# A change to a kernel

A Trainium2 kernel in Tile for eight cores. Each change is traced through the code before it is run; then its result is given, and at the end why.

## The inputs

From the reference program:

~~~python
D_MODEL = 1024
BATCH = 1
SEQ = 512
DEPTH = 1
N_META = 16
ATT_HEADS = 8
ATT_KV_HEADS = 2
ATT_HEAD_DIM = 64
ATT_REP = ATT_HEADS // ATT_KV_HEADS
WINDOW = 128
BLOCK = 128
GLA_HEADS = 4
GLA_DK = 64
GLA_DV = 128
GLA_RANK = 16
GLA_TAU = 16.0
GLA_CHUNK = 64
N_DIR = 2
ATT_WIDTH = ATT_HEADS * ATT_HEAD_DIM
ATT_KV_WIDTH = ATT_KV_HEADS * ATT_HEAD_DIM
GLA_QK_WIDTH = GLA_HEADS * GLA_DK
GLA_WIDTH = GLA_HEADS * GLA_DV
MIX_WIDTH = ATT_WIDTH + GLA_WIDTH
PROJ_WIDTHS = (ATT_WIDTH, ATT_KV_WIDTH, ATT_KV_WIDTH, GLA_QK_WIDTH, GLA_QK_WIDTH, GLA_WIDTH, GLA_WIDTH, N_DIR * GLA_RANK)
IN_WIDTH = sum(PROJ_WIDTHS)
SPLIT_POINTS = tuple(int(v) for v in np.cumsum(PROJ_WIDTHS)[:-1])
D_FF = 2816
LN_EPS = 1e-5
DN_ALPHA = (2.0 * DEPTH) ** 0.25
DN_BETA = (8.0 * DEPTH) ** -0.25
kernel_name = "hymba_swa_gla_macaron_deepnorm_encoder"
_drawn_inputs = setup_float32
def setup_float32(seed: int = 0) -> dict:
    key = jax.random.key(0)
    ks = jax.random.split(key, 24)
    nrm = jax.random.normal
    f32 = jnp.float32
    def gain(k, shape):
        return 1.0 + 0.02 * nrm(k, shape, f32)
    def small(k, shape, s=0.02):
        return s * nrm(k, shape, f32)
    return {
        'x': nrm(ks[0], (BATCH, SEQ, D_MODEL), f32),
        'meta_tokens': nrm(ks[1], (N_META, D_MODEL), f32),
        'ln_in_g': gain(ks[2], (D_MODEL,)),
        'ln_in_b': small(ks[3], (D_MODEL,)),
        'ffn1_ln_g': gain(ks[4], (DEPTH, D_MODEL)),
        'ffn1_ln_b': small(ks[5], (DEPTH, D_MODEL)),
        'ffn1_w_gate': nrm(ks[6], (DEPTH, D_MODEL, D_FF), f32) * D_MODEL ** -0.5,
        'ffn1_w_up': nrm(ks[7], (DEPTH, D_MODEL, D_FF), f32) * D_MODEL ** -0.5,
        'ffn1_w_down': nrm(ks[8], (DEPTH, D_FF, D_MODEL), f32) * (D_FF ** -0.5 * DN_BETA),
        'w_in': nrm(ks[9], (DEPTH, D_MODEL, IN_WIDTH), f32) * D_MODEL ** -0.5,
        'attn_sink': small(ks[10], (DEPTH, ATT_HEADS), 0.5),
        'gla_gate_w2': nrm(ks[11], (DEPTH, N_DIR, GLA_RANK, GLA_QK_WIDTH), f32) * GLA_RANK ** -0.5,
        'gla_gate_b': small(ks[12], (DEPTH, N_DIR, GLA_QK_WIDTH), 0.1),
        'gla_norm_g': gain(ks[13], (DEPTH, GLA_DV)),
        'w_out': nrm(ks[14], (DEPTH, MIX_WIDTH, D_MODEL), f32) * (MIX_WIDTH ** -0.5 * DN_BETA),
        'mix_ln_g': gain(ks[15], (DEPTH, D_MODEL)),
        'mix_ln_b': small(ks[16], (DEPTH, D_MODEL)),
        'ffn2_w_gate': nrm(ks[17], (DEPTH, D_MODEL, D_FF), f32) * D_MODEL ** -0.5,
        'ffn2_w_up': nrm(ks[18], (DEPTH, D_MODEL, D_FF), f32) * D_MODEL ** -0.5,
        'ffn2_w_down': nrm(ks[19], (DEPTH, D_FF, D_MODEL), f32) * (D_FF ** -0.5 * DN_BETA),
        'ffn2_ln_g': gain(ks[20], (DEPTH, D_MODEL)),
        'ffn2_ln_b': small(ks[21], (DEPTH, D_MODEL)),
    }
def setup_float32(seed=0):
    import zlib
    import numpy as np
    out = dict(_drawn_inputs(seed))
    spreads = {}
    factors = {'attn_sink': 25.626,
     'gla_gate_b': 6.229,
     'gla_norm_g': 23.912,
     'mix_ln_g': 2.828,
     'mix_ln_b': 2.817,
     'ffn2_ln_g': 8.71,
     'ffn2_ln_b': 8.111}
    for name, (base, spread) in spreads.items():
        noise = np.random.default_rng([zlib.crc32(name.encode()), seed]).standard_normal(out[name].shape)
        drawn = base * np.exp(spread * noise) if base else spread * noise
        out[name] = __import__('jax').numpy.asarray(drawn.astype(out[name].dtype))
    for name, factor in factors.items():
        out[name] = (out[name] * factor).astype(out[name].dtype)
    return out
def setup_inputs():
    return {k: jnp.asarray(v).astype(jnp.bfloat16) for k, v in setup_float32(0).items()}
~~~

## The kernel

This version passes the check below. Parts that the changes do not touch are left out, as marked.

~~~python
import ml_dtypes
import numpy as np
import concourse.bass as bass
from concourse import mybir
BF = mybir.dt.bfloat16
F32 = mybir.dt.float32
U16 = mybir.dt.uint16
ACT = mybir.ActivationFunctionType
ALU = mybir.AluOpType
AX = mybir.AxisListType
ALL = ("core_a", "core_b", "hbm")
G = [list(range(8))]
D, DT, FF = 1024, 8, 352
MT = [(0, 128), (128, 128), (256, 96)]
ALPHA = float(2.0 ** 0.25)
EPS = 1e-5
CL = 1024.0
NEG = -30000.0
BW = 401
# ... lines 20 to 32 left out
def _consts():
    bf = ml_dtypes.bfloat16
    s = np.arange(128)
    ident = np.eye(128)
    ones = np.ones((128, 128)) / 1024.0
    ones2 = np.ones((128, 128)) / 128.0
    le = (s[:, None] <= s[None, :]).astype(np.float64)
    mid = (s <= 63).astype(np.float64)[:, None]
    tf = np.concatenate([le - mid, mid, 1.0 - mid], axis=1)
    ge = (s[:, None] >= s[None, :]).astype(np.float64)
    midb = (s >= 64).astype(np.float64)[:, None]
    tb = np.concatenate([ge - midb, midb, 1.0 - midb], axis=1)
# ... lines 45 to 50 left out
    bias = np.zeros((8, 128, BW))
# ... lines 52 to 55 left out
def kernel(tc, ins, outs):
    nc = tc.nc
    cst_np, bias_np = _consts()
    cst_d = nc.inline_tensor(cst_np, name="cst")
    bias_d = nc.inline_tensor(bias_np, name="biasall")
    NCST = cst_np.shape[1]
    NH = (34, 32)
    ET = mybir.EngineType
    with tc.sbuf_pool(name="w", bufs=1) as wp, \
         tc.sbuf_pool(name="a", bufs=1) as ap, \
         tc.sbuf_pool(name="t", bufs=2) as tp, \
         tc.psum_pool(name="p", bufs=8) as pp, \
# ... lines 68 to 73 stand in the diff
        A2A = dict(rearrange="R p S f -> S p R f")
        gh0 = [ap.tile([128, 8, DT * n], BF, name="gh0%d" % i) for i, n in enumerate(NH)]
        rcv1 = [ap.tile([128, 8, DT * n], BF, name="rcv1%d" % i) for i, n in enumerate(NH)]
        gh1 = [ap.tile([128, 8, DT * n], BF, name="gh1%d" % i) for i, n in enumerate(NH)]
        mrecv = ap.tile([128, 8, 64], BF, name="mrecv")
        gh2 = [ap.tile([128, 8, DT * 32], BF, name="gh2%d" % i) for i in range(2)]
        rcv2 = [ap.tile([128, 8, DT * 32], BF, name="rcv2%d" % i) for i in range(2)]
        go = ap.tile([64, 8, D], BF, name="go")
        shared = [t[:] for t in gh0 + rcv1 + gh1 + [mrecv] + gh2 + rcv2] + [go[0:32], go[32:64]]
        with tc.collective(replica_groups=G, shared_outs=shared, sems=13) as cc:
            sems = list(cc.sems)
            def send(dst, src, **kw):
# ... lines 86 to 91 stand in the diff
            nc.sync.dma_start(out=xt[0:32, :], in_=x[0, bass.ds(pid * 32, 32), :])
            nc.sync.dma_start(out=xt[34:66, :], in_=x[0, bass.ds(pid * 32 + 256, 32), :])
            nc.scalar.dma_start(out=xt[32:34, :], in_=ins["meta_tokens"][:, :])
            cst = wp.tile([128, NCST], BF, name="cst_sb")
            nc.scalar.dma_start(out=cst[:], in_=cst_d[:, :])
            off = 0
            def take(n, rows=128):
                nonlocal off
                v = cst[0:rows, off:off + n]
                off += n
                return v
            ident = take(128)
            ones = take(128)
            ones2 = take(128)
            tf = take(130)
            tb = take(130)
            tm = take(16, 16)
            maskb = take(256)
# ... lines 110 to 121 stand in the diff
            gb = wp.tile([1, 128], BF, name="gb")
            nc.vector.memset(w2b[:], 0.0)
            def ffn_tiles(pre):
                return [wp.tile([128, DT, FF], BF, name=pre + "wg"),
                        wp.tile([128, DT, FF], BF, name=pre + "wu"),
                        wp.tile([128, 3, D], BF, name=pre + "wd")]
            w1 = ffn_tiles("ffn1")
            w2 = ffn_tiles("ffn2")
            def load_gu(eng, dst, src):
                eng.dma_start(out=dst[:], in_=src[0].rearrange("(kt p) f -> p kt f", p=128))
            def load_down(eng, dst, src):
                eng.dma_start(out=dst[:, 0:2, :], in_=src[0, 0:256, :].rearrange("(m p) d -> p m d", p=128))
# ... lines 134 to 150 stand in the diff
            wvx = wp.tile([128, DT, 256], BF, name="wvx")
            wgg = wp.tile([128, DT, 512], BF, name="wgg")
            wo = wp.tile([128, 8, D], BF, name="wo")
            bias = wp.tile([128, BW], BF, name="bias")
            hq = (pid // 2) * 64
            kvh = (pid // 4) * 64
            def gate_on(tile_ap, src_ap):
                nc.vector.tensor_copy(tile_ap, src_ap)
            def load_mix():
                nc.sync.dma_start(out=wvx[:, :, 0:64], in_=win[:, :, bass.ds(kvh + 640, 64)])
                nc.sync.dma_start(out=wvx[:, :, 64:128], in_=win[:, :, bass.ds(pid * 64 + 1280, 64)])
                nc.sync.dma_start(out=wa[:, :, 0:64], in_=win[:, :, bass.ds(pid * 64, 64)])
                nc.sync.dma_start(out=wa[:, :, 64:128], in_=win[:, :, bass.ds(kvh + 512, 64)])
                nc.sync.dma_start(out=wq[:, :, 0:64], in_=win[:, :, bass.ds(hq + 768, 64)])
                nc.sync.dma_start(out=wk[:, :, 0:64], in_=win[:, :, bass.ds(hq + 1024, 64)])
                nc.sync.dma_start(out=bias[:], in_=bias_d[bass.ds(pid * 128, 128), :])
                nc.sync.dma_start(out=bias[:, 400:401], in_=ins["attn_sink"][0:1, 0:1].to_broadcast([128, 1]))
                nc.gpsimd.tensor_copy(wq[:, :, 64:128], wq[:, :, 0:64])
# ... lines 169 to 178 stand in the diff
            def rsqrt_act(out, v, tag, bias=0.0):
# ... lines 180 to 245 stand in the diff
                for wt in w[0:2]:
                    p = ps([128, 8 * n])
                    for k in range(DT):
                        nc.tensor.matmul(p[0:ms, :], lhsT=wt[:, k, m0:m0 + ms], rhs=gath[:, :, k * n:k * n + n],
                                         start=(k == 0), stop=(k == DT - 1))
                    out.append(p)
                return out
            def gu_act(pgu, n, m, hid):
                ms = MT[m][1]
                sg = tp.tile([128, 8 * n], BF, name="sg", tag="sg")
                nc.scalar.activation(sg[0:ms, :], pgu[0][0:ms, :], ACT.Silu)
                nc.vector.tensor_tensor(hid[0:ms, m, :], sg[0:ms, :], pgu[1][0:ms, :], op=ALU.mult)
            def gu(w, gath, n, m, hid):
                gu_act(gu_pe(w, gath, n, m), n, m, hid)
            def down(w, hid, n, snd):
                for k in range(DT):
# ... lines 262 to 265 left out
                    dst = snd[:, :, k * n:k * n + n]
                    src = pd[:].rearrange("p (s j) -> p s j", j=n)
# ... lines 268 to 271 left out
            def reduce_half(recv, n, hown):
                N = DT * n
                uw = tp.tile([128, 2, DT, n], BF, name="uw", tag="uw")
# ... lines 275 to 277 left out
                nc.vector.tensor_tensor(c[:], a[:, 0:2, :], a[:, 2:4, :], op=ALU.add)
                e = ap.tile([128, N], BF, name="re", tag="re")
                nc.vector.tensor_tensor(e[:], c[:, 0, :], c[:, 1, :], op=ALU.add)
                nc.vector.scalar_tensor_tensor(flat(uw[:, 0]), hown, ALPHA, e[:], op0=ALU.mult, op1=ALU.add)
                return uw
            def ln_sq(uw):
                nc.scalar.activation(uw[:, 1], uw[:, 0], ACT.Square)
            def ln_stats(uw, n):
                st = ps([128, 2, n])
# ... lines 287 to 314 stand in the diff
            gate_on(wvx[0:1, 0, 0:1], hid[0][0:1, 0, 0:1])
            load_mix()
            for m in (1, 2):
# ... lines 318 to 323 stand in the diff
            ln_sq(uwA)
            gate_on(wgg[0:1, 0, 0:1], uwA[0:1, 0, 0, 0:1])
            load_wgg()
# ... lines 327 to 335 stand in the diff
            q_sb = ap.tile([128, 512], BF, name="q_sb")
            k_sb = ap.tile([128, 512], BF, name="k_sb")
            km_sb = ap.tile([64, 16], BF, name="km_sb")
            aq = ap.tile([64, 512], BF, name="aq")
            ak = ap.tile([64, 529], BF, name="ak")
            nc.vector.memset(ak[:, 528:529], 0.0)
            vsb = ap.tile([128, 4, 128], BF, name="vsb")
# ... lines 343 to 359 stand in the diff
            def logsig(xps, npart, shape, out):
                ab = tp.tile(shape, F32, name="ls_a%d" % len(shape))
                nc.scalar.activation(ab[0:npart], xps, ACT.Abs)
                nc.scalar.activation(ab[0:npart], ab[0:npart], ACT.Exp, scale=-1.0)
                nc.scalar.activation(ab[0:npart], ab[0:npart], ACT.Ln, bias=1.0)
                nc.vector.scalar_tensor_tensor(out, xps, 0.0, ab[0:npart], op0=ALU.min, op1=ALU.subtract)
            def proj(wt, hf):
                n = NH[hf]
                p = ps([128, 8 * n])
# ... lines 369 to 389 left out
            def att_qk(hf):
                pa = proj(wa, hf)
                nc.scalar.activation(real(aq[:], hf), pa[0:64, :, 0:32], ACT.Copy, scale=0.125)
# ... lines 393 to 395 left out
            def gla_qk(hf):
                pq = proj(wq, hf)
                nc.scalar.activation(real(q_sb[:], hf), pq[:, :, 0:32], ACT.Copy, scale=0.125)
                pk = proj(wk, hf)
                nc.scalar.activation(real(k_sb[:], hf), pk[:, :, 0:32], ACT.Copy)
# ... lines 401 to 421 stand in the diff
                ptk = ps([128, 2, 128], BF)
                for bl in range(2):
                    n = 2 * hf + bl
                    nc.tensor.transpose(ptk[:, bl, :], kt_[:, 128 * n:128 * n + 128], ident)
                for bl in range(2):
                    ts = slice(256 * hf + 128 * bl, 256 * hf + 128 * bl + 128)
                    nc.tensor.matmul(paf[:, bl, :], lhsT=kt_[0:64, ts], rhs=qt[0:64, ts], start=True, stop=True)
                    nc.tensor.matmul(pab[:, bl, :], lhsT=kt_[64:128, ts], rhs=qt[64:128, ts], start=True, stop=True)
                nc.vector.tensor_copy(ktT[:, 2 * hf:2 * hf + 2, :], ptk[:])
                nc.scalar.activation(at[:, 2 * hf:2 * hf + 2, :], paf[:], ACT.Copy)
                nc.vector.copy_predicated(at[:, 2 * hf:2 * hf + 2, :], maskb.bitcast(U16).rearrange("p (b t) -> p b t", t=128), pab[:])
            def tok_out(p0, n):
                hf = n // 2
                return msend[p0:p0 + 64, 4 * (n % 2):4 * (n % 2) + 4, hf, :]
            def att_scores(n):
                lo = max(0, 128 * (n - 1))
                hi = min(512, 128 * (n + 2))
                kw = hi - lo
                W = kw + 17
                sc = ps([128, BW])
                b0_ = 128 if n == 0 else 0
                nc.tensor.matmul(sc[:, 0:kw], lhsT=ident, rhs=bias[:, b0_:b0_ + kw], start=True, stop=False)
                qa = aq[:, 128 * n:128 * n + 128]
                nc.tensor.matmul(sc[:, 0:kw], lhsT=qa, rhs=ak[:, lo:hi], start=False, stop=True)
                nc.tensor.matmul(sc[:, kw:W], lhsT=ident, rhs=bias[:, 384:401], start=True, stop=False)
                nc.tensor.matmul(sc[:, kw:W], lhsT=qa, rhs=ak[:, 512:529], start=False, stop=True)
                return sc, lo, kw, W
            def att_soft(a):
                sc, lo, kw, W = a
                mx = tp.tile([128, 1], F32, name="mx")
                nc.vector.tensor_reduce(mx[:], sc[:, 0:W], axis=AX.X, op=ALU.max, negate=True)
                pr = tp.tile([128, BW], BF, name="pr")
                den = tp.tile([128, 1], F32, name="den")
                nc.scalar.activation(pr[:, 0:W], sc[:, 0:W], ACT.Exp, bias=mx[:], accum_out=den[:])
                rden = tp.tile([128, 1], F32, name="rden")
                nc.vector.reciprocal(rden[:], den[:])
                pn = tp.tile([128, BW], BF, name="pn")
                nc.vector.tensor_scalar(pn[:, 0:W - 1], pr[:, 0:W - 1], rden[:], None, op0=ALU.mult)
                return pn
            def att_out(n, a, pn):
                sc, lo, kw, W = a
                nb = kw // 128
                pt = ps([128, 4, 128], BF)
                for j in range(nb):
                    nc.tensor.transpose(pt[:, j, :], pn[:, 128 * j:128 * j + 128], ident)
                nc.tensor.transpose(pt[0:16, 3, :], pn[:, kw:kw + 16], ident)
                pT = tp.tile([128, 4, 128], BF, name="pT")
                nc.vector.tensor_copy(pT[:, 0:nb, :], pt[:, 0:nb, :])
                nc.scalar.activation(pT[0:16, 3, :], pt[0:16, 3, :], ACT.Copy)
                po = ps([128, 128])
                for j in range(nb):
# ... lines 473 to 483 stand in the diff
                nc.vector.tensor_copy(hcm[:, 4 * k:4 * k + 4, :].rearrange("p k (c j) -> p k c j", j=2),
                                      gh1[0][:, :, 136 * k:136 * k + 136].rearrange("p c (k j) -> p k c j", j=34)[:, :, :, 32:34])
            pxA = values(hcA)
            pm = ps([16, 256])
            for k in range(DT):
                nc.tensor.matmul(pm[:], lhsT=hcm[:, k, :], rhs=wvx[:, k, :], start=(k == 0), stop=(k == DT - 1))
                if k == 0:
                    nc.tensor.matmul(pm[:, 128:256], lhsT=onerow[:, 0:16], rhs=gb[:], start=False, stop=False)
            logsig(pxA[:, :, 128:256], 128, [128, 2, 128], lg[:, 0:2, :])
            nc.vector.tensor_copy(vsb[:, 0:2, :], pxA[:, :, 0:128])
            logsig(pm[:, 128:256], 16, [16, 128], lgm[:])
# ... lines 495 to 507 stand in the diff
            within(0)
            pcm = ps([64, 16])
            nc.tensor.matmul(pcm[:], lhsT=lgm[:, 0:64], rhs=tm, start=True, stop=True)
            em = tp.tile([64, 16], F32, name="em")
# ... lines 512 to 613 stand in the diff
            def finish_half(hf, h3):
                pf = ps([32, D], BF)
                for k in range(DT):
                    nc.tensor.transpose(pf[:, 128 * k:128 * k + 128], h3[:, k, :], ident)
                osb = ap.tile([32, D], BF, name="osb", tag="osb")
                nc.vector.tensor_copy(osb[:, 0:512], pf[:, 0:512])
                nc.scalar.activation(osb[:, 512:1024], pf[:, 512:1024], ACT.Copy)
                send(go[32 * hf:32 * hf + 32], osb[:], **GATHER)
                nc.sync.dma_start(out=outs[0][0, 256 * hf:256 * hf + 256, :].rearrange("(r j) d -> j r d", j=32), in_=go[32 * hf:32 * hf + 32])
            for m in range(3):
                gu(w2, gh2[0], 32, m, hid2[0])
            down(w2, hid2[0], 32, snd2[0])
            send(rcv2[0][:], snd2[0][:], **A2A)
            gu(w2, gh2[1], 32, 0, hid2[1])
            pg1 = gu_pe(w2, gh2[1], 32, 1)
            uwA = reduce_half(rcv2[0], 32, flat(h2[0][:]))
            ln_sq(uwA)
            gu_act(pg1, 32, 1, hid2[1])
# ... lines 632 to 639 stand in the diff
            finish_half(0, h3A)
            uwB = reduce_half(rcv2[1], 32, flat(h2[1][:]))
# ... lines 642 to 646 stand in the diff
~~~

## The check

Each version is built for the chip and then run in the instruction-level simulator with its race detector on. The run must end, and the outputs must be finite and agree with the reference within bounds. A version can fail by a data race, a semaphore race, a deadlock, NaN or inf, wrong values, a read of memory that it has not written, or a refusal by the build. The simulator fills memory that was never written with NaN and refuses most reads of bytes that still belong to an earlier tile. Tile gives a tile its slot at its first write; tiles of one tag take their slots in the order in which the code first writes them, while other ready work may be reordered; a deadlock over slots is found when the kernel is built.

## Change 1, to the kernel above

~~~diff
--- before.py
+++ after.py
@@ -68,6 +68,10 @@
          tc.manual_schedule(engines={ET.PE, ET.Activation, ET.DVE, ET.SP, ET.Pool}):
         def ps(shape, dtype=F32):
             return pp.tile(shape, dtype, tag="ps", name="ps")
+        def warm(reps):
+            p = ps([128, 512])
+            for _ in range(reps):
+                nc.tensor.matmul(p[:], lhsT=ident, rhs=cst[:, 0:512], start=True, stop=True)
         def flat(t):
             return t.rearrange("p a b -> p (a b)")
         GATHER = dict(repeat="R p f -> S p R f")
@@ -86,6 +90,7 @@
                 sem = sems.pop(0)
                 inc = cc.remote_dma_broadcast_einops(dst, src, remote_sem=sem, **kw)
                 cc.wait_inc(sem, inc, acquire=[dst])
+            nc.scalar.preload_act_table_set("natural_log_exp_and_others")
             pid = nc.sync.partition_id()
             x = ins["x"]
             xt = ap.tile([66, D], BF, name="xt", tag="xt")
@@ -110,12 +115,12 @@
             vec0 = wp.tile([16, 128], BF, name="vec0")
             vec1 = wp.tile([66, 128], BF, name="vec1")
             nc.vector.memset(vec1[:], 0.0)
-            def load_vec(dst, n):
+            def load_vec(eng, dst, n):
                 s = ins[n]
                 s = s[:] if len(s.shape) == 1 else s[0, :]
-                nc.scalar.dma_start(out=dst, in_=s.rearrange("(dt p) -> dt p", p=128))
-            load_vec(vec0[0:8, :], "ln_in_g")
-            load_vec(vec0[8:16, :], "ln_in_b")
+                eng.dma_start(out=dst, in_=s.rearrange("(dt p) -> dt p", p=128))
+            load_vec(nc.scalar, vec0[0:8, :], "ln_in_g")
+            load_vec(nc.scalar, vec0[8:16, :], "ln_in_b")
             win = ins["w_in"][0].rearrange("(kt p) c -> p kt c", p=128)
             wz = wp.tile([128, DT, 32], BF, name="wz")
             w2b = wp.tile([32, 128], BF, name="w2b")
@@ -134,17 +139,11 @@
                 eng.dma_start(out=dst[0:96, 2, :], in_=src[0, 256:352, :])
             load_gu(nc.scalar, w1[0], ins["ffn1_w_gate"])
             load_gu(nc.sync, w1[1], ins["ffn1_w_up"])
-            nc.scalar.dma_start(out=wz[:], in_=win[:, :, 2304:2336])
-            nc.scalar.dma_start(out=w2b[0:16, 0:64], in_=ins["gla_gate_w2"][0, 0, :, :])
-            nc.scalar.dma_start(out=w2b[16:32, 64:128], in_=ins["gla_gate_w2"][0, 1, :, :])
-            nc.scalar.dma_start(out=gb[0:1, :], in_=ins["gla_gate_b"][0:1, :, :].rearrange("o n k -> o (n k)"))
             load_down(nc.sync, w1[2], ins["ffn1_w_down"])
-            for i, n in enumerate(["ffn1_ln_g", "ffn1_ln_b", "mix_ln_g", "mix_ln_b", "ffn2_ln_g", "ffn2_ln_b"]):
-                load_vec(vec1[8 * i:8 * i + 8, :], n)
+            nc.gpsimd.dma_start(out=w2b[0:16, 0:64], in_=ins["gla_gate_w2"][0, 0, :, :])
+            nc.gpsimd.dma_start(out=w2b[16:32, 64:128], in_=ins["gla_gate_w2"][0, 1, :, :])
+            nc.gpsimd.dma_start(out=gb[0:1, :], in_=ins["gla_gate_b"][0:1, :, :].rearrange("o n k -> o (n k)"))
             ng = ins["gla_norm_g"]
-            nc.scalar.dma_start(out=vec1[64:65, 64:128], in_=ng[0:1, 0:64])
-            nc.scalar.dma_start(out=vec1[65:66, 64:128], in_=ng[0:1, 64:128])
-            nc.scalar.preload_act_table_set("silu_and_others")
             wq = wp.tile([128, DT, 128], BF, name="wq")
             wk = wp.tile([128, DT, 128], BF, name="wk")
             wa = wp.tile([128, DT, 128], BF, name="wa")
@@ -169,10 +168,9 @@
                 nc.gpsimd.tensor_copy(wk[:, :, 64:128], wk[:, :, 0:64])
             def load_wgg():
                 nc.sync.dma_start(out=wgg[:], in_=win[:, :, 1792:2304])
-            def load_wo():
+            def load_wo(i):
                 wout = ins["w_out"][0]
-                nc.sync.dma_start(out=wo[0:64, :, :], in_=wout[0:512, :].rearrange("(r p) d -> p r d", p=64))
-                nc.sync.dma_start(out=wo[64:128, :, :], in_=wout[512:1024, :].rearrange("(r p) d -> p r d", p=64))
+                nc.sync.dma_start(out=wo[64 * i:64 * i + 64, :, :], in_=wout[512 * i:512 * i + 512, :].rearrange("(r p) d -> p r d", p=64))
             I32 = mybir.dt.int32
             epsc = wp.tile([128, 1], F32, name="epsc")
             nc.vector.memset(epsc[:], EPS)
@@ -180,66 +178,67 @@
                 lnv = tp.tile(list(v.shape), F32, name=tag, tag=tag)
                 nc.scalar.activation(lnv[:], v, ACT.Ln, bias=bias)
                 nc.scalar.activation(out, lnv[:], ACT.Exp, scale=-0.5)
-            def rsqrt_newton(out, v, tag):
+            def rsqrt_newton(eng, out, v, tag):
                 y = tp.tile(list(v.shape), F32, name=tag + "y", tag=tag + "y")
-                nc.vector.tensor_scalar(y[:].bitcast(I32), v.bitcast(I32), -0.5, 1597463007.0, op0=ALU.mult, op1=ALU.add)
+                eng.tensor_scalar(y[:].bitcast(I32), v.bitcast(I32), -0.5, 1597463007.0, op0=ALU.mult, op1=ALU.add)
+                a = tp.tile(list(v.shape), F32, name=tag + "a", tag=tag + "a")
                 for it in range(2):
-                    a = tp.tile(list(v.shape), F32, name=tag + "a", tag=tag + "a")
-                    nc.vector.scalar_tensor_tensor(a[:], y[:], -0.5, y[:], op0=ALU.mult, op1=ALU.mult)
-                    b = tp.tile(list(v.shape), F32, name=tag + "b", tag=tag + "b")
-                    nc.vector.tensor_tensor(b[:], a[:], v, op=ALU.mult)
-                    if it == 1:
-                        nc.vector.scalar_tensor_tensor(out, b[:], 1.5, y[:], op0=ALU.add, op1=ALU.mult)
-                    else:
-                        y2 = tp.tile(list(v.shape), F32, name=tag + "z", tag=tag + "z")
-                        nc.vector.scalar_tensor_tensor(y2[:], b[:], 1.5, y[:], op0=ALU.add, op1=ALU.mult)
-                        y = y2
+                    eng.tensor_tensor(a[:], y[:], y[:], op=ALU.mult)
+                    eng.tensor_tensor(a[:], a[:], v, op=ALU.mult)
+                    eng.tensor_scalar(a[:], a[:], -0.5, 1.5, op0=ALU.mult, op1=ALU.add)
+                    eng.tensor_tensor(out if it == 1 else y[:], a[:], y[:], op=ALU.mult)
             st6 = tp.tile([66, 2, 6], F32, name="st6")
             for i in range(2):
                 nc.vector.bn_stats(st6[:, i, :], xt[:, 512 * i:512 * i + 512])
             mv = tp.tile([66, 2], F32, name="mv")
             nc.vector.bn_aggr(mv[:], st6[:])
             rstd0 = tp.tile([66, 1], F32, name="rstd0")
-            var0 = tp.tile([66, 1], F32, name="var0")
-            nc.vector.tensor_scalar(var0[:], mv[:, 1:2], EPS, None, op0=ALU.add)
-            rsqrt_newton(rstd0[:], var0[:], "nz")
+            rsqrt_act(rstd0[:], mv[:, 1:2], "r0", bias=epsc[0:66, :])
+            nc.scalar.preload_act_table_set("silu_and_others")
+            nc.scalar.dma_start(out=wz[:], in_=win[:, :, 2304:2336])
+            for i, n in enumerate(["ffn1_ln_g", "ffn1_ln_b", "mix_ln_g", "mix_ln_b", "ffn2_ln_g", "ffn2_ln_b"]):
+                load_vec(nc.scalar, vec1[8 * i:8 * i + 8, :], n)
+            nc.scalar.dma_start(out=vec1[64:65, 64:128], in_=ng[0:1, 0:64])
+            nc.scalar.dma_start(out=vec1[65:66, 64:128], in_=ng[0:1, 64:128])
             xn = ap.tile([66, D], BF, name="xn", tag="gsn")
-            nc.vector.tensor_scalar(xn[:], xt[:], mv[:, 0:1], rstd0[:], op0=ALU.subtract, op1=ALU.mult)
+            for i in range(2):
+                nc.vector.tensor_scalar(xn[:, 512 * i:512 * i + 512], xt[:, 512 * i:512 * i + 512], mv[:, 0:1], rstd0[:], op0=ALU.subtract, op1=ALU.mult)
             vps0 = ps([128, 16], BF)
             nc.tensor.transpose(vps0[:], vec0[:], ident[0:16, 0:16])
             vt0 = wp.tile([128, 16], F32, name="vt0")
             nc.scalar.activation(vt0[:], vps0[:], ACT.Copy)
-            xps = [ps([128, 4, 66], BF) for _ in range(2)]
+            warm(9)
+            xps = ps([128, DT, 66], BF)
             h0 = [ap.tile([128, DT, n], BF, name="h0%d" % i) for i, n in enumerate(NH)]
             for k in range(DT):
-                nc.tensor.transpose(xps[k % 2][:, k // 2, :], xn[:, 128 * k:128 * k + 128], ident[0:66, 0:66])
+                nc.tensor.transpose(xps[:, k, :], xn[:, 128 * k:128 * k + 128], ident[0:66, 0:66])
             for hf in range(2):
-                for k in range(DT):
-                    s = xps[k % 2][:, k // 2, 34 * hf:34 * hf + NH[hf]]
-                    if k % 2 == 0:
-                        nc.vector.tensor_scalar(h0[hf][:, k, :], s, vt0[:, k:k + 1], vt0[:, 8 + k:9 + k], op0=ALU.mult, op1=ALU.add)
-                    else:
-                        nc.scalar.activation(h0[hf][:, k, :], s, ACT.Identity, bias=vt0[:, 8 + k:9 + k], scale=vt0[:, k:k + 1])
+                n = NH[hf]
+                xg = ap.tile([128, DT, n], F32, name="xg%d" % hf, tag="lt%d" % (hf + 1))
+                nc.vector.tensor_tensor(xg[:], xps[:, :, 34 * hf:34 * hf + n], vt0[:, 0:8].unsqueeze(2).to_broadcast([128, DT, n]), op=ALU.mult)
+                nc.vector.tensor_tensor(h0[hf][:], xg[:], vt0[:, 8:16].unsqueeze(2).to_broadcast([128, DT, n]), op=ALU.add)
                 send(gh0[hf][:], flat(h0[hf][:]), **GATHER)
-            vps = ps([128, 66], BF)
-            nc.tensor.transpose(vps[:], vec1[:], ident[0:66, 0:66])
+            warm(7)
             vt = wp.tile([128, 66], F32, name="vt")
-            nc.vector.tensor_copy(vt[:], vps[:])
+            onerow = wp.tile([1, 128], BF, name="onerow")
             def gvec(i):
                 return vt[:, 16 * i:16 * i + 8], vt[:, 16 * i + 8:16 * i + 16]
             normg = vt[64:128, 64:66]
-            onerow = wp.tile([1, 128], BF, name="onerow")
-            nc.vector.memset(onerow[:], 1.0)
-            zps = ps([32, DT, 128], BF)
-            for k in range(DT):
-                nc.tensor.transpose(zps[:, k, :], wz[:, k, :], ident)
-            wzt = wp.tile([32, DT, 128], BF, name="wzt")
-            nc.vector.tensor_copy(wzt[:], zps[:])
-            for q in range(2):
-                cps = ps([128, 4, 128])
-                for k in range(4):
-                    nc.tensor.matmul(cps[:, k, :], lhsT=wzt[:, 4 * q + k, :], rhs=w2b[:], start=True, stop=True)
-                nc.vector.tensor_copy(wvx[:, 4 * q:4 * q + 4, 128:256], cps[:])
+            def prep():
+                vps = ps([128, 66], BF)
+                nc.tensor.transpose(vps[:], vec1[:], ident[0:66, 0:66])
+                nc.vector.tensor_copy(vt[:], vps[:])
+                nc.vector.memset(onerow[:], 1.0)
+                zps = ps([32, DT, 128], BF)
+                for k in range(DT):
+                    nc.tensor.transpose(zps[:, k, :], wz[:, k, :], ident)
+                wzt = wp.tile([32, DT, 128], BF, name="wzt")
+                nc.vector.tensor_copy(wzt[:], zps[:])
+                for q in range(2):
+                    cps = ps([128, 4, 128])
+                    for k in range(4):
+                        nc.tensor.matmul(cps[:, k, :], lhsT=wzt[:, 4 * q + k, :], rhs=w2b[:], start=True, stop=True)
+                    nc.vector.tensor_copy(wvx[:, 4 * q:4 * q + 4, 128:256], cps[:])
             def gu_pe(w, gath, n, m):
                 m0, ms = MT[m]
                 out = []
@@ -287,28 +286,31 @@
                 for k in range(DT):
                     nc.tensor.matmul(st[:], lhsT=ones, rhs=uw[:, :, k, :], start=(k == 0), stop=(k == DT - 1))
                 return st
-            def ln_back(uw, st, n, li, out, newton):
-                g, b = gvec(li)
+            def ln_t1(uw, st, n, li):
                 msq = tp.tile([128, n], F32, name="msq", tag="msq")
                 nc.scalar.activation(msq[:], st[:, 0, :], ACT.Square)
-                t1 = ap.tile([128, DT, n], F32, name="lt1", tag="lt1")
+                t1 = tp.tile([128, DT, n], F32, name="lt1", tag="lt1")
                 nc.vector.tensor_tensor(t1[:], uw[:, 0], st[:, 0, :].unsqueeze(1).to_broadcast([128, DT, n]), op=ALU.subtract)
                 var = tp.tile([128, n], F32, name="var", tag="var")
                 nc.vector.scalar_tensor_tensor(var[:], msq[:], EPS, st[:, 1, :], op0=ALU.subtract, op1=ALU.subtract, reverse1=True)
                 nc.vector.tensor_scalar(var[:], var[:], EPS, None, op0=ALU.max)
+                return t1, var
+            def ln_rs(var, n, newton):
                 rs = tp.tile([128, n], F32, name="rs", tag="rs")
                 if newton:
-                    rsqrt_newton(rs[:], var[:], "nw")
+                    rsqrt_newton(nc.gpsimd, rs[:], var[:], "nw")
                 else:
                     rsqrt_act(rs[:], var[:], "ra_")
-                t2 = ap.tile([128, DT, n], F32, name="lt2", tag="lt2")
-                nc.vector.tensor_tensor(t2[:], t1[:], rs[:].unsqueeze(1).to_broadcast([128, DT, n]), op=ALU.mult)
-                for k in range(DT):
-                    if k % 2 == 0:
-                        nc.vector.tensor_scalar(out[:, k, :], t2[:, k, :], g[:, k:k + 1], b[:, k:k + 1], op0=ALU.mult, op1=ALU.add)
-                    else:
-                        nc.scalar.activation(out[:, k, :], t2[:, k, :], ACT.Identity, bias=b[:, k:k + 1], scale=g[:, k:k + 1])
+                return rs
+            def ln_g(t1, n, li):
+                g, _ = gvec(li)
+                nc.vector.tensor_tensor(t1[:], t1[:], g.unsqueeze(2).to_broadcast([128, DT, n]), op=ALU.mult)
+            def ln_out(t1, rs, n, li, out):
+                _, b = gvec(li)
+                nc.vector.tensor_tensor(t1[:], t1[:], rs[:].unsqueeze(1).to_broadcast([128, DT, n]), op=ALU.mult)
+                nc.vector.tensor_tensor(out[:], t1[:], b.unsqueeze(2).to_broadcast([128, DT, n]), op=ALU.add)
             h1 = [ap.tile([128, DT, n], BF, name="h1%d" % i) for i, n in enumerate(NH)]
+            h1c = ap.tile([128, DT, 64], BF, name="h1c")
             snd1 = [ap.tile([128, 8, DT * n], BF, name="snd1%d" % i, tag="snd%d" % i) for i, n in enumerate(NH)]
             hid = [ap.tile([128, 3, 8 * n], BF, name="hid%d" % i, tag="hid%d" % i) for i, n in enumerate(NH)]
             gu(w1, gh0[0], 34, 0, hid[0])
@@ -318,6 +320,7 @@
                 gu(w1, gh0[0], 34, m, hid[0])
             down(w1, hid[0], 34, snd1[0])
             send(rcv1[0][:], snd1[0][:], **A2A)
+            prep()
             gu(w1, gh0[1], 32, 0, hid[1])
             pg1 = gu_pe(w1, gh0[1], 32, 1)
             uwA = reduce_half(rcv1[0], 34, flat(h0[0][:]))
@@ -327,9 +330,13 @@
             gu_act(pg1, 32, 1, hid[1])
             stA = ln_stats(uwA, 34)
             pg2 = gu_pe(w1, gh0[1], 32, 2)
-            ln_back(uwA, stA, 34, 0, h1[0], True)
+            t1, var = ln_t1(uwA, stA, 34, 0)
+            rs = ln_rs(var, 34, True)
+            ln_g(t1, 34, 0)
+            gu_act(pg2, 32, 2, hid[1])
+            ln_out(t1, rs, 34, 0, h1[0])
             send(gh1[0][:], flat(h1[0][:]), **GATHER)
-            gu_act(pg2, 32, 2, hid[1])
+            nc.gpsimd.tensor_copy(h1c[:, :, 0:32], h1[0][:, :, 0:32])
             nc.scalar.preload_act_table_set("natural_log_exp_and_others")
             down(w1, hid[1], 32, snd1[1])
             send(rcv1[1][:], snd1[1][:], **A2A)
@@ -343,17 +350,18 @@
             vm = ap.tile([16, 128], BF, name="vm")
             lg = ap.tile([128, 4, 128], BF, name="lg")
             lgm = ap.tile([16, 128], BF, name="lgm")
-            E = ap.tile([128, 4, 130], BF, name="E")
-            Ex = ap.tile([128, 4, 2], F32, name="Ex")
+            E = ap.tile([128, 4, 128], BF, name="E")
             En = ap.tile([128, 4, 128], BF, name="En")
             qt = ap.tile([128, 512], BF, name="qt")
             kt_ = ap.tile([128, 512], BF, name="kt_")
             at = ap.tile([128, 4, 128], BF, name="at")
             ktT = ap.tile([128, 4, 128], BF, name="ktT")
-            S = ap.tile([128, 4, 64], BF, name="S")
-            nc.vector.memset(S[64:128, 3, :], 0.0)
-            Pg = ap.tile([128, 4, 64], F32, name="Pg")
+            S = ap.tile([128, 64, 4], BF, name="S")
+            Pg = ap.tile([128, 64, 4], F32, name="Pg")
+            nc.vector.memset(Pg[64:128, :, 0], 0.0)
             gd = ap.tile([128, 4], F32, name="gd")
+            nc.vector.memset(gd[:, 0:1], 0.0)
+            gdx = ap.tile([128, 64, 4], F32, name="gdx")
             msend = ap.tile([128, 8, 2, 32], BF, name="msend")
             def real(t, hf):
                 return t[:, 256 * hf:256 * hf + 256].rearrange("p (c j) -> p c j", j=32)
@@ -401,21 +409,36 @@
                 if hf == 0:
                     nc.vector.tensor_copy(km_sb[:].rearrange("p (c j) -> p c j", j=2), pk[0:64, :, 32:34])
             def decays(hf):
-                pc = ps([128, 2, 130])
+                pc = ps([128, 2, 128])
                 for bl in range(2):
                     n = 2 * hf + bl
-                    nc.tensor.matmul(pc[0:64, bl, :], lhsT=lg[:, n, 0:64], rhs=tf, start=True, stop=True)
-                    nc.tensor.matmul(pc[64:128, bl, :], lhsT=lg[:, n, 64:128], rhs=tb, start=True, stop=True)
-                cc_ = tp.tile([128, 2, 130], F32, name="cc_")
+                    nc.tensor.matmul(pc[0:64, bl, :], lhsT=lg[:, n, 0:64], rhs=tf[:, 0:128], start=True, stop=True)
+                    nc.tensor.matmul(pc[64:128, bl, :], lhsT=lg[:, n, 64:128], rhs=tb[:, 0:128], start=True, stop=True)
+                cc_ = tp.tile([128, 2, 128], F32, name="cc_")
                 nc.vector.tensor_scalar(cc_[:], pc[:], CL, -CL, op0=ALU.min, op1=ALU.max)
-                nc.scalar.activation(En[:, 2 * hf:2 * hf + 2, :], cc_[:, :, 0:128], ACT.Exp, scale=-1.0 / 16.0)
-                nc.scalar.activation(E[:, 2 * hf:2 * hf + 2, 0:128], cc_[:, :, 0:128], ACT.Exp, scale=1.0 / 16.0)
-                nc.scalar.activation(Ex[:, 2 * hf:2 * hf + 2, :], cc_[:, :, 128:130], ACT.Exp, scale=1.0 / 16.0)
+                nc.scalar.activation(En[:, 2 * hf:2 * hf + 2, :], cc_[:], ACT.Exp, scale=-1.0 / 16.0)
+                nc.scalar.activation(E[:, 2 * hf:2 * hf + 2, :], cc_[:], ACT.Exp, scale=1.0 / 16.0)
                 sl = slice(256 * hf, 256 * hf + 256)
                 nc.vector.tensor_tensor(kt_[:, sl].rearrange("p (b t) -> p b t", t=128), k_sb[:, sl].rearrange("p (b t) -> p b t", t=128),
                                         En[:, 2 * hf:2 * hf + 2, :], op=ALU.mult)
                 nc.vector.tensor_tensor(qt[:, sl].rearrange("p (b t) -> p b t", t=128), q_sb[:, sl].rearrange("p (b t) -> p b t", t=128),
-                                        E[:, 2 * hf:2 * hf + 2, 0:128], op=ALU.mult)
+                                        E[:, 2 * hf:2 * hf + 2, :], op=ALU.mult)
+            def edges():
+                pe_ = ps([128, 4, 2])
+                for n in range(4):
+                    nc.tensor.matmul(pe_[0:64, n, :], lhsT=lg[:, n, 0:64], rhs=tf[:, 128:130], start=True, stop=True)
+                    nc.tensor.matmul(pe_[64:128, 3 - n, :], lhsT=lg[:, n, 64:128], rhs=tb[:, 128:130], start=True, stop=True)
+                ce = tp.tile([128, 4, 2], F32, name="ce")
+                nc.vector.tensor_scalar(ce[:], pe_[:], CL, -CL, op0=ALU.min, op1=ALU.max)
+                Ex = tp.tile([128, 4, 2], F32, name="Ex")
+                nc.scalar.activation(Ex[:], ce[:], ACT.Exp, scale=1.0 / 16.0)
+                nc.vector.tensor_tensor(gd[:, 1:4], Ex[:, 0:3, 1], Ex[:, 1:4, 0], op=ALU.mult)
+                nc.gpsimd.tensor_copy(gdx[:], gd[:].unsqueeze(1).to_broadcast([128, 64, 4]))
+                nc.vector.tensor_scalar(Pg[0:64, :, 0], pS[:], Ex[0:64, 0, 0:1], None, op0=ALU.mult)
+            def block_sums(hf):
+                for n in (2 * hf, 2 * hf + 1):
+                    nc.tensor.matmul(pP[0:64, n, :], lhsT=ktT[:, n, 0:64], rhs=vsb[:, n, 64:128], start=True, stop=True)
+                    nc.tensor.matmul(pP[64:128, 3 - n, :], lhsT=ktT[:, n, 64:128], rhs=vsb[:, n, 64:128], start=True, stop=True)
             def within(hf):
                 paf = ps([128, 2, 128])
                 pab = ps([128, 2, 128])
@@ -473,11 +496,20 @@
                     nc.tensor.matmul(po[0:64, :], lhsT=vsb[:, lo // 128 + j, 0:64], rhs=pT[:, j, :], start=(j == 0), stop=False)
                 nc.tensor.matmul(po[0:64, :], lhsT=vm[:, 0:64], rhs=pT[0:16, 3, :], start=False, stop=True)
                 nc.scalar.activation(tok_out(0, n), po[0:64, :].rearrange("p (c j) -> p c j", j=32), ACT.Copy)
-            def gla_out(n):
-                pg_ = ps([128, 128])
-                nc.tensor.matmul(pg_[64:128, :], lhsT=vsb[:, n, 64:128], rhs=at[:, n, :], start=True, stop=False)
-                nc.tensor.matmul(pg_[64:128, :], lhsT=S[:, n, :], rhs=qt[:, 128 * n:128 * n + 128], start=False, stop=True)
-                nc.vector.tensor_copy(tok_out(64, n), pg_[64:128, :].rearrange("p (c j) -> p c j", j=32))
+            def gla_out(hf):
+                pg_ = ps([128, 2, 128])
+                for bl in range(2):
+                    n = 2 * hf + bl
+                    ts = slice(128 * n, 128 * n + 128)
+                    nc.tensor.matmul(pg_[64:128, bl, :], lhsT=vsb[:, n, 64:128], rhs=at[:, n, :], start=True, stop=False)
+                    nc.tensor.matmul(pg_[64:128, bl, :], lhsT=S[0:64, :, n], rhs=qt[0:64, ts], start=False, stop=False)
+                    nc.tensor.matmul(pg_[64:128, bl, :], lhsT=S[64:128, :, 3 - n], rhs=qt[64:128, ts], start=False, stop=True)
+                dst = msend[64:128, :, hf, :]
+                src = pg_[64:128].rearrange("p b (c j) -> p (b c) j", j=32)
+                if hf == 0:
+                    nc.scalar.activation(dst, src, ACT.Copy)
+                else:
+                    nc.vector.tensor_copy(dst, src)
             hcA = hc_copy(0)
             hcm = tp.tile([128, DT, 16], BF, name="hcm")
             for k in range(2):
@@ -495,13 +527,17 @@
             nc.vector.tensor_copy(vm[:], pm[:, 0:128])
             att_qk(0)
             uwB = reduce_half(rcv1[1], 32, flat(h0[1][:]))
-            gate_on(w2[0][0:1, 0, 0:1], uwB[0:1, 0, 0, 0:1])
-            load_gu(nc.sync, w2[0], ins["ffn2_w_gate"])
+            gate_on(wo[0:1, 0, 0:1], uwB[0:1, 0, 0, 0:1])
+            load_wo(0)
             ln_sq(uwB)
             gla_qk(0)
             stB = ln_stats(uwB, 32)
-            ln_back(uwB, stB, 32, 0, h1[1], False)
+            t1, var = ln_t1(uwB, stB, 32, 0)
+            rs = ln_rs(var, 32, False)
+            ln_g(t1, 32, 0)
+            ln_out(t1, rs, 32, 0, h1[1])
             send(gh1[1][:], flat(h1[1][:]), **GATHER)
+            nc.gpsimd.tensor_copy(h1c[:, :, 32:64], h1[1][:])
             decays(0)
             a0 = att_scores(0)
             pn0 = att_soft(a0)
@@ -512,102 +548,95 @@
             nc.scalar.activation(em[:], pcm[:], ACT.Exp, scale=1.0 / 16.0)
             ktm = tp.tile([64, 16], BF, name="ktm")
             nc.vector.tensor_tensor(ktm[:], km_sb[:], em[:], op=ALU.mult)
+            pgt = ps([128, 8, 64])
+            for r in range(8):
+                for k in range(DT):
+                    nc.tensor.matmul(pgt[64:128, r, :], lhsT=wgg[:, k, 64 * r:64 * r + 64], rhs=h1c[:, k, :],
+                                     start=(k == 0), stop=(k == DT - 1))
             ptm = ps([16, 64], BF)
             nc.tensor.transpose(ptm[:], ktm[:], ident[0:64, 0:64])
             ktmT = tp.tile([16, 64], BF, name="ktmT")
             nc.vector.tensor_copy(ktmT[:], ptm[:])
             pS = ps([64, 64])
             nc.tensor.matmul(pS[:], lhsT=ktmT[:], rhs=vm[:, 64:128], start=True, stop=True)
-            nc.vector.tensor_scalar(S[0:64, 0, :], pS[:], Ex[0:64, 0, 0:1], None, op0=ALU.mult)
-            pPA = ps([128, 2, 64])
-            for n in range(2):
-                nc.tensor.matmul(pPA[:, n, :], lhsT=ktT[:, n, :], rhs=vsb[:, n, 64:128], start=True, stop=True)
+            pP = ps([128, 4, 64])
+            block_sums(0)
             att_out(0, a0, pn0)
-            pgt = ps([128, 8, 64])
-            for r in range(8):
-                for hf in range(2):
-                    for k in range(DT):
-                        nc.tensor.matmul(pgt[64:128, r, 32 * hf:32 * hf + 32], lhsT=wgg[:, k, 64 * r:64 * r + 64], rhs=h1[hf][:, k, 0:32],
-                                         start=(k == 0), stop=(k == DT - 1))
             ge = ap.tile([128, 8, 64], F32, name="ge")
-            nc.scalar.activation(ge[64:128], pgt[64:128], ACT.Exp, scale=-1.0)
-            gp = ap.tile([128, 8, 64], F32, name="gp")
-            nc.vector.tensor_copy(gp[64:128], pgt[64:128])
-            gsn = ap.tile([128, 4, 2, 64], F32, name="gsn", tag="gsn")
+            nc.scalar.activation(ge[64:128], pgt[64:128], ACT.Abs)
+            gsn = ap.tile([128, 8, 64], F32, name="gsn", tag="gsn")
             hcB = hc_copy(1)
-            gate_on(wo[0:1, 0, 0:1], hcB[1][0:1, 0, 0, 0:1])
             gate_on(wo[64:65, 0, 0:1], hcB[1][64:65, 0, 0, 0:1])
-            load_wo()
+            load_wo(1)
+            load_gu(nc.sync, w2[0], ins["ffn2_w_gate"])
             load_gu(nc.sync, w2[1], ins["ffn2_w_up"])
             load_down(nc.sync, w2[2], ins["ffn2_w_down"])
             att_qk(1)
+            nc.scalar.activation(ge[64:128], ge[64:128], ACT.Exp, scale=-1.0)
+            nc.scalar.activation(ge[64:128], ge[64:128], ACT.Ln, bias=1.0)
+            a1 = att_scores(1)
             pxB = values(hcB)
-            a1 = att_scores(1)
             pn1 = att_soft(a1)
+            a2 = att_scores(2)
             logsig(pxB[:, :, 128:256], 128, [128, 2, 128], lg[:, 2:4, :])
             nc.vector.tensor_copy(vsb[:, 2:4, :], pxB[:, :, 0:128])
+            nc.vector.scalar_tensor_tensor(ge[64:128], pgt[64:128], 0.0, ge[64:128], op0=ALU.min, op1=ALU.subtract)
             gla_qk(1)
-            a2 = att_scores(2)
+            pn2 = att_soft(a2)
+            decays(1)
+            edges()
             a3 = att_scores(3)
-            decays(1)
             att_out(1, a1, pn1)
-            pn2 = att_soft(a2)
             within(1)
-            nc.vector.tensor_tensor(gd[0:64, 0:3], Ex[0:64, 0:3, 1], Ex[0:64, 1:4, 0], op=ALU.mult)
-            nc.vector.tensor_tensor(gd[64:128, 1:4], Ex[64:128, 1:4, 1], Ex[64:128, 0:3, 0], op=ALU.mult)
-            pPB = ps([128, 2, 64])
-            for n in range(2):
-                nc.tensor.matmul(pPB[:, n, :], lhsT=ktT[:, 2 + n, :], rhs=vsb[:, 2 + n, 64:128], start=True, stop=True)
-            for n in range(4):
-                pP = pPA if n < 2 else pPB
-                if n < 3:
-                    nc.vector.tensor_scalar(Pg[0:64, n, :], pP[0:64, n % 2, :], gd[0:64, n:n + 1], None, op0=ALU.mult)
-                if n > 0:
-                    nc.scalar.activation(Pg[64:128, n, :], pP[64:128, n % 2, :], ACT.Copy, scale=gd[64:128, n:n + 1])
-            for i in range(3):
-                nc.vector.scalar_tensor_tensor(S[0:64, i + 1, :], S[0:64, i, :], gd[0:64, i:i + 1], Pg[0:64, i, :], op0=ALU.mult, op1=ALU.add)
-                j = 3 - i
-                nc.vector.scalar_tensor_tensor(S[64:128, j - 1, :], S[64:128, j, :], gd[64:128, j:j + 1], Pg[64:128, j, :], op0=ALU.mult, op1=ALU.add)
+            block_sums(1)
+            nc.vector.tensor_tensor(Pg[:, :, 1:4], pP[:, 0:3, :].rearrange("p s e -> p e s"), gdx[:, :, 1:4], op=ALU.mult)
+            nc.vector.tensor_tensor_scan(S[:].rearrange("p e s -> p (e s)"), gdx[:].rearrange("p e s -> p (e s)"), Pg[:].rearrange("p e s -> p (e s)"), 0.0, op0=ALU.mult, op1=ALU.add)
             pn3 = att_soft(a3)
             att_out(2, a2, pn2)
-            for n in range(4):
-                gla_out(n)
+            gla_out(0)
+            gla_out(1)
             att_out(3, a3, pn3)
             send(mrecv[:], msend[:].rearrange("p s h j -> p s (h j)"), **A2A)
-            nc.vector.tensor_scalar(ge[64:128], ge[64:128], 1.0, None, op0=ALU.add)
-            nc.vector.reciprocal(ge[64:128], ge[64:128])
-            nc.vector.tensor_tensor(gp[64:128], gp[64:128], ge[64:128], op=ALU.mult)
-            nc.vector.tensor_tensor(gsn[64:128], gp[64:128].rearrange("p (h e) j -> p h e j", e=2),
+            nc.scalar.activation(ge[64:128], ge[64:128], ACT.Exp)
+            nc.vector.tensor_tensor(ge[64:128], pgt[64:128], ge[64:128], op=ALU.mult)
+            nc.vector.tensor_tensor(gsn[64:128].rearrange("p (h e) j -> p h e j", e=2), ge[64:128].rearrange("p (h e) j -> p h e j", e=2),
                                     normg.unsqueeze(1).unsqueeze(3).to_broadcast([64, 4, 2, 64]), op=ALU.mult)
-            osq = ap.tile([128, 4, 2, 64], BF, name="osq")
-            mr4 = mrecv[64:128].rearrange("p (h e) j -> p h e j", e=2)
-            nc.vector.tensor_tensor(osq[64:128], mr4, mr4, op=ALU.mult)
+            osq = ap.tile([128, 8, 64], BF, name="osq")
+            nc.vector.tensor_tensor(osq[64:128], mrecv[64:128], mrecv[64:128], op=ALU.mult)
+            osq4 = osq[64:128].rearrange("p (h e) j -> p h e j", e=2)
             pss = ps([128, 4, 64])
             for e in range(2):
-                nc.tensor.matmul(pss[64:128], lhsT=ones2[64:128, 0:64], rhs=osq[64:128, :, e, :], start=(e == 0), stop=(e == 1))
+                nc.tensor.matmul(pss[64:128], lhsT=ones2[64:128, 0:64], rhs=osq4[:, :, e, :], start=(e == 0), stop=(e == 1))
             rms = ap.tile([128, 4, 64], F32, name="rms")
-            lnr = ap.tile([128, 4, 64], F32, name="lnr")
-            nc.scalar.activation(lnr[64:128], pss[64:128], ACT.Ln, bias=epsc[64:128, :])
-            nc.scalar.activation(rms[64:128], lnr[64:128], ACT.Exp, scale=-0.5)
-            og = ap.tile([128, 4, 2, 64], F32, name="og", tag="xt")
-            nc.vector.tensor_tensor(og[64:128], mr4, gsn[64:128], op=ALU.mult)
-            for e in range(2):
-                nc.vector.tensor_tensor(mr4[:, :, e, :], og[64:128, :, e, :], rms[64:128], op=ALU.mult)
+            nc.scalar.activation(rms[64:128], pss[64:128], ACT.Ln, bias=epsc[64:128, :])
+            nc.scalar.activation(rms[64:128], rms[64:128], ACT.Exp, scale=-0.5)
+            nc.vector.tensor_tensor(gsn[64:128], mrecv[64:128], gsn[64:128], op=ALU.mult)
+            nc.vector.tensor_tensor(mrecv[64:128].rearrange("p (h e) j -> p h e j", e=2), gsn[64:128].rearrange("p (h e) j -> p h e j", e=2),
+                                    rms[64:128].unsqueeze(2).to_broadcast([64, 4, 2, 64]), op=ALU.mult)
             h2 = [ap.tile([128, DT, 32], BF, name="h2%d" % i) for i in range(2)]
-            pw = [ps([128, DT, 32]) for _ in range(2)]
+            pw = ps([128, DT, 64])
+            for k in range(DT):
+                for r in range(8):
+                    nc.tensor.matmul(pw[:, k, :], lhsT=wo[:, r, 128 * k:128 * k + 128], rhs=mrecv[:, r, :],
+                                     start=(r == 0), stop=(r == 7))
             uws = []
             for hf in range(2):
-                for k in range(DT):
-                    for r in range(8):
-                        nc.tensor.matmul(pw[hf][:, k, :], lhsT=wo[:, r, 128 * k:128 * k + 128], rhs=mrecv[:, r, 32 * hf:32 * hf + 32],
-                                         start=(r == 0), stop=(r == 7))
-            for hf in range(2):
                 uw = tp.tile([128, 2, DT, 32], BF, name="uw", tag="uw")
-                nc.vector.scalar_tensor_tensor(uw[:, 0], h1[hf][:, :, 0:32], ALPHA, pw[hf][:], op0=ALU.mult, op1=ALU.add)
+                nc.vector.scalar_tensor_tensor(uw[:, 0], h1[hf][:, :, 0:32], ALPHA, pw[:, :, 32 * hf:32 * hf + 32], op0=ALU.mult, op1=ALU.add)
                 ln_sq(uw)
-                st = ln_stats(uw, 32)
-                ln_back(uw, st, 32, 1, h2[hf], False)
-                send(gh2[hf][:], flat(h2[hf][:]), **GATHER)
+                uws.append(uw)
+            sts = [ln_stats(uw, 32) for uw in uws]
+            warm(13)
+            tA, vA = ln_t1(uws[0], sts[0], 32, 1)
+            rA = ln_rs(vA, 32, False)
+            ln_g(tA, 32, 1)
+            ln_out(tA, rA, 32, 1, h2[0])
+            send(gh2[0][:], flat(h2[0][:]), **GATHER)
+            tB, vB = ln_t1(uws[1], sts[1], 32, 1)
+            rB = ln_rs(vB, 32, False)
+            ln_g(tB, 32, 1)
+            ln_out(tB, rB, 32, 1, h2[1])
+            send(gh2[1][:], flat(h2[1][:]), **GATHER)
             nc.scalar.preload_act_table_set("silu_and_others")
             snd2 = [ap.tile([128, 8, DT * 32], BF, name="snd2%d" % i, tag="snd%d" % i) for i in range(2)]
             hid2 = [ap.tile([128, 3, 256], BF, name="hid2%d" % i, tag="hid%d" % i) for i in range(2)]
@@ -632,8 +661,11 @@
             stA = ln_stats(uwA, 32)
             pg2 = gu_pe(w2, gh2[1], 32, 2)
             h3A = tp.tile([128, DT, 32], BF, name="h3")
-            ln_back(uwA, stA, 32, 2, h3A, True)
+            t1, var = ln_t1(uwA, stA, 32, 2)
+            rs = ln_rs(var, 32, True)
+            ln_g(t1, 32, 2)
             gu_act(pg2, 32, 2, hid2[1])
+            ln_out(t1, rs, 32, 2, h3A)
             nc.scalar.preload_act_table_set("natural_log_exp_and_others")
             down(w2, hid2[1], 32, snd2[1])
             send(rcv2[1][:], snd2[1][:], **A2A)
@@ -642,5 +674,8 @@
             ln_sq(uwB)
             stB = ln_stats(uwB, 32)
             h3B = tp.tile([128, DT, 32], BF, name="h3")
-            ln_back(uwB, stB, 32, 2, h3B, False)
+            t1, var = ln_t1(uwB, stB, 32, 2)
+            rs = ln_rs(var, 32, False)
+            ln_g(t1, 32, 2)
+            ln_out(t1, rs, 32, 2, h3B)
             finish_half(1, h3B)
~~~

### Trace

1. Hunks in order.
   - `warm(reps)`: a "ps" tile of one full bank, no reader.
   - A natural-log table preload, and `load_vec` takes an engine.
   - w2b and gb loads move to the Pool queue; the wz and vec1 loads move later on ACT.
   - `load_wo(i)` loads half of wo.
   - `rsqrt_newton(eng, ...)` is rewritten, and rstd0 goes through Ln/Exp.
   - xn is written in halves, xps becomes one tile, and xg uses tags lt1 and lt2.
   - `prep()` defers vt, onerow, wzt and wvx[.., 128:256].
   - `ln_back` is split into four functions, with lt1 now in `tp`.
   - h1c is added, filled by Pool.
   - E shrinks, S and Pg become [128, 64, 4], and gdx is added.
   - `edges()` and `block_sums()` are new.
   - `gla_out(hf)` has three matmuls per block.
   - The mixer order changes, pgt lives longer, pw becomes one tile, and `ln_out` is used at the end.

2. Are the `warm` operands written and in range? The tile [128, 512] F32 is 2048 B, one bank. `cst[:, 0:512]` needs NCST of at least 512. The takes before tb give 128+128+128+130 = 514, so the slice is inside. cst is loaded by `nc.scalar.dma_start(out=cst[:], ...)` before the first call. Every matmul has start=True and nothing reads the result. Closed.

3. Start-up LayerNorm. `rsqrt_act(rstd0[:], mv[:, 1:2], "r0", bias=epsc[0:66, :])` follows the memset of epsc, and `bn_aggr` writes mv. Ln and Exp share the set preloaded at the top, and silu is preloaded afterwards. xps is [128, 8, 66] BF, 1056 B. Each transpose starts at 132k bytes with an even run of 66, so the two-slot write of a 2-byte transpose lands correctly. xg is read into `h0[hf][:]`, which is complete before its send. Closed.

4. Does anything read vt, onerow or wvx[128:256] before `prep()`? `prep()` runs after `send(rcv1[0][:], ...)`. The first `gvec` use is in `ln_g(t1, 34, 0)`, later. onerow is printed in the `pm` matmul, later still. `load_mix` touches wvx columns 0:128 only, so prep's 128:256 is disjoint. The vec1 and w2b memsets stand before the DMAs that fill parts of them. Closed.

5. Newton on Pool: `rsqrt_newton(nc.gpsimd, rs[:], var[:], "nw")`. var, y, a and rs are SBUF tiles, so the Trainium skill's rule that GpSimd cannot touch PSUM holds. y0 = -0.5·bits + 1597463007. Then a = y², a·v, -0.5a+1.5, times y, twice: the same Newton formula as the old one. All writes are on the same partitions as the reads. Closed.

6. LayerNorm split. Old: t1·rs·g + b. New: t1·g, then ·rs, then +b. g as `unsqueeze(2)` is [128, 8, n], and rs as `unsqueeze(1)` is also [128, 8, n]. lt1 in `tp` has two slots; tA is finished before tB is first written. Closed.

7. h1c. `h1c[:, :, 0:32]` takes h1[0]'s first 32 of 34, and `h1c[:, :, 32:64]` takes h1[1]. pgt's matmuls come after both copies in the text. pgt is 8·64·4 = 2048 B, one bank. Closed.

8. Scan arithmetic, forward half. Position s: gd[s] = Ex[s-1, 1]·Ex[s, 0], Pg[s] = pP[s-1]·gd[s], state = state·gd[s] + Pg[s]. The old code gave S[i+1] = S[i]·gd[i] + Pg[i] with gd[i] = Ex[i,1]·Ex[i+1,0]. For s=1 and i=0 they agree, and for s=3 they use Ex[2,1]·Ex[3,0], as before. At s=0, gd is 0 by memset, so each new e restarts from Pg[.., 0] = pS·Ex[0,0].
   Backward half: block n sits at position 3-n in both `pe_` and `pP`. Position 1 is block 2: gd = Ex(block 3, 1)·Ex(block 2, 0), the old j=3. Position 0 has Pg = 0, matching the old S[3]=0. `gla_out` reads `S[64:128, :, 3 - n]`. Values agree, and every element of gdx, Pg and S is written before its read.

9. Can "ps" run out of its eight slots? Long holders after `pP`: pgt, pS, pP. att_out(0) adds pt and po: 5. sc1 and pxB: 5. After att_soft(a1), sc2: 5. pxB is read out; gla_qk brings pq and pk; att_soft(a2) frees sc2. pc and pe_ follow, and `edges` ends pS. Then pgt, pP, sc3 plus within's three tiles: 6. After the scan, pgt and sc3, then pt and po. The count stays below 8 in program order. pn has two slots: pn1 and pn2 live, pn1 used by att_out(1) before pn3. No slot cycle appears.

10. PSUM writes in `edges` and `block_sums`. All have K=128, with outputs at partitions 0:64 and 64:128, hence different column tiles. Each is a complete start/stop group, so a cleared bit harms no later add. Closed.

11. `gla_out`, block bl=0 of hf=0:
   - `lhsT=vsb[:, n, 64:128], rhs=at[:, n, :]`, K=128, start.
   - `lhsT=S[0:64, :, n], rhs=qt[0:64, ts]`, K=64, rows 0..63.
   - `lhsT=S[64:128, :, 3 - n], rhs=qt[64:128, ts]`, K=64, rows 64..127.

   All three write `pg_[64:128, bl, :]`. Can the last two run together? The row tile follows the operands' start partition: (0, 64) and (64, 64) in the array. The Trainium skill's TensorE page says matmuls on different row groups run concurrently, a few nanoseconds apart. Its PSUM page says different row tiles must not access one bank at the same time, that software has to synchronize them, and that such pairs in one bank × quadrant raise the collision or give wrong sums.

12. Does anything order the pair? Both are TensorE instructions, adjacent, with no instruction between them. S comes from one scan and qt is long finished, so both are ready together. Tile gives two TensorE instructions queue order only, which does not cover different row tiles. The same pair recurs for bl=1 and for hf=1: four pairs. The old `gla_out` used one K=128 matmul, `lhsT=S[:, n, :]`, and had no such pair. `within` writes its rows 0:64 and 64:128 products to separate tiles paf and pab, so separate banks.

13. Other places. pss uses rows 64:128 only. pw is [128, 8, 64] F32, 2048 B, with K=128 groups run one after another. mrecv's final in-place write takes gsn and rms only. The gate x·exp(min(x,0) - ln(1+exp(-|x|))) equals x·sigmoid(x). The wo halves are gated separately before their loads. No fault there.

14. Weighing. Arithmetic, first writes and slots close. The one access left open is the pair of adjacent row-tile matmuls into one bank × quadrant in `gla_out`, present on every schedule because PE order is fixed. The forecast is a PSUM bank conflict reported as a race; the doubt is whether the simulator's detector models row tiles running side by side.

Verdict before the run: it fails with a data race (chance of passing: 37 in 100).

### Result

The version failed with a data race.

~~~text
concourse.bass_interp.WorkerRaceCondition: Worker process crashed during simulation: 1 (exit code 1), 2 (exit code 1), 3 (exit code 1), 4 (exit code 1), 5 (exit code 1), 6 (exit code 1), 7 (exit code 1), 8 (exit code 1)
Worker 1 raised bass_rust.PsumBankConflict: PSUM bank conflict (core 0): PE WRITE(ps_990) and the earlier PE WRITE(ps_990) both use PSUM bank 5, partitions 64-95, and nothing orders them: the earlier instruction is PE instruction #876 and engine PE is only synchronized with PE instructions through #864. PSUM collision: two Tensor Engine matmuls from different row tiles (stationary operands at SBUF partitions 0 and 64, tiling mode 64x64) write the same PSUM bank quadrant (partitions 64-127 and 64-127) without ordering. The PE array runs different row tiles of one tiling mode concurrently; on tr [cut]
Prior Instruction I-992 :  PE Matmult out=[dt.float32@ps_990_set+16384:[[256, 64], [1, 128]]] in=[dt.bfloat16@qt_543_set:[[512, 64], [1, 128]], dt.bfloat16@S_547_set:[[256, 64], [4, 64]]] start_tensor_calc=False stop_tensor_calc=False tile_size=(64, 64) tile_position=(0, 64) ldweights=False  layer=timed_kernel
Current Instruction I-993 :  PE Matmult out=[dt.float32@ps_990_set+16384:[[256, 64], [1, 128]]] in=[dt.bfloat16@qt_543_set+32768:[[512, 64], [1, 128]], dt.bfloat16@S_547_set+16387:[[256, 64], [4, 64]]] start_tensor_calc=False stop_tensor_calc=True tile_size=(64, 64) tile_position=(64, 64) ldweights=False  layer=timed_kernel
Prior Instruction Traceback:
File "kernel.py", line 596, in kernel
gla_out(0)
File "kernel.py", line 505, in gla_out
nc.tensor.matmul(pg_[64:128, bl, :], lhsT=S[0:64, :, n], rhs=qt[0:64, ts], start=False, stop=False)
~~~

## Trying a fix

Steps 11 and 12 found it. I-992 (`S[0:64, :, n]`, tile position 64x64 mode (0, 64)) and I-993 (`S[64:128, :, 3 - n]`, position (64, 64)) both write `ps_990`, bank 5; PE is synchronized only through #864, and the earlier write is #876. The message's middle is cut. A full-row matmul from block-aligned states removes the pair.

~~~diff
--- before.py
+++ after.py
@@ -503,6 +503,5 @@
                     ts = slice(128 * n, 128 * n + 128)
                     nc.tensor.matmul(pg_[64:128, bl, :], lhsT=vsb[:, n, 64:128], rhs=at[:, n, :], start=True, stop=False)
-                    nc.tensor.matmul(pg_[64:128, bl, :], lhsT=S[0:64, :, n], rhs=qt[0:64, ts], start=False, stop=False)
-                    nc.tensor.matmul(pg_[64:128, bl, :], lhsT=S[64:128, :, 3 - n], rhs=qt[64:128, ts], start=False, stop=True)
+                    nc.tensor.matmul(pg_[64:128, bl, :], lhsT=Sn[:, n, :], rhs=qt[:, ts], start=False, stop=True)
                 dst = msend[64:128, :, hf, :]
                 src = pg_[64:128].rearrange("p b (c j) -> p (b c) j", j=32)
@@ -592,4 +591,8 @@
             nc.vector.tensor_tensor(Pg[:, :, 1:4], pP[:, 0:3, :].rearrange("p s e -> p e s"), gdx[:, :, 1:4], op=ALU.mult)
             nc.vector.tensor_tensor_scan(S[:].rearrange("p e s -> p (e s)"), gdx[:].rearrange("p e s -> p (e s)"), Pg[:].rearrange("p e s -> p (e s)"), 0.0, op0=ALU.mult, op1=ALU.add)
+            Sn = ap.tile([128, 4, 64], BF, name="Sn", tag="xt")
+            nc.vector.tensor_copy(Sn[0:64], S[0:64].rearrange("p e s -> p s e"))
+            for n in range(4):
+                nc.vector.tensor_copy(Sn[64:128, n, :], S[64:128, :, 3 - n])
             pn3 = att_soft(a3)
             att_out(2, a2, pn2)
~~~

`Sn[:, n, :]` pairs the forward state with the backward state of block n, so one K=128 product equals the two K=64 products and no row tiles differ. The copies write every element and keep partitions. `Sn` needs 512 B in the 2048 B slot of `xt`, dead since start-up, so space and PSUM slots stay unchanged. The remaining risk is a fault after `gla_out(0)` that the crash hid; the steps closed for that part make it small. Chance of passing: 86 in 100.

The patched version passed the check.

The run confirms that one K=128 product per block, with `Sn` in the `xt` slot, ends the conflict and keeps the outputs within bounds; the patched version was not run on a chip. It cures the fault and keeps the single scan. It gives up the split product in `gla_out` and puts five VectorE copies between the scan and `gla_out(0)`. No other printed place needs mending.

## Why change 1 failed

The Trainium skill's PSUM page decides it: different row tiles must not access one bank at the same time, and software must order them. Queue order alone does not. A chip would be harmed: the skill records error 1004 at four or more fp32 columns per matmul for such pairs, and these write 128. Before the change, one K=128 matmul with `lhsT=S[:, n, :]` had no second row tile.

The trace in hindsight. The forecast was right; steps 11 and 12 decided it. Step 9 holds, and the build found no deadlock over slots. The pass of the patched version bears out the scan arithmetic of step 8. The result settles the doubt in step 14: the detector does model row tiles.

To carry over. When a full-K matmul is split into accumulating matmuls whose stationary operands start at different partitions, check whether the pieces become different row tiles of one tiling mode writing one PSUM bank quadrant with nothing but queue order between them; if so, keep the full-K matmul by aligning the operands first, or give each row tile its own PSUM tile and add the products afterwards, or order the writes.
